# Adaptive-norm blocks mixing gated delta recurrence, latent attention and convolution

A Trainium2 kernel in Tile, and a series of changes to it. Each change is traced through the code, then its result is given.

Each layer normalizes token tiles, forms projections with split high and low float32r matmuls, runs a two-direction chunked recurrence and a softmax attention, and joins the branches in `finish`. Python generators are lanes of `sch`, which advances a modelled clock and so fixes the order in which instructions are written; dependencies between instructions follow that order. In attention, `a_max` and `a_shift` put the negated maximum into row 96 of `qt`. `a_scores` then writes exponentials into `probT`, `a_pv` accumulates values in `u["po"]` and sums in `vt[:, 5 + r]`, and `a_out` divides and stores to `bx_d`. SBUF tags such as "T5" and "P4" and eight PSUM banks are shared through a fixed number of slots.

## The inputs

The reference program's inputs, by name, type and shape:

~~~text
x: float32 [1, 1024, 1024]
c: float32 [1, 1024]
ctx: float32 [1, 256, 1024]
c_ctx: float32 [1024]
w_ada: float32 [2, 1024, 3072]
b_ada: float32 [2, 3072]
norm_g: float32 [2, 1024]
w_in: float32 [2, 1024, 3696]
gdn_conv: float32 [2, 5, 1536]
gdn_a_log: float32 [2, 2, 4]
gdn_dt_bias: float32 [2, 2, 4]
gdn_norm_g: float32 [2, 128]
mla_q_norm_g: float32 [2, 192]
mla_w_qb: float32 [2, 192, 384]
mla_kv_norm_g: float32 [2, 128]
mla_w_kvb: float32 [2, 128, 512]
conv_w: float32 [2, 3, 256]
w_out: float32 [2, 1024, 1024]
final_norm_g: float32 [1024]
~~~

## The kernel

This version passes the check below. Parts that the changes do not touch are left out, as marked.

~~~python
from contextlib import ExitStack
import concourse.bass as bass
import concourse.tile as tile
from concourse import mybir
from concourse._compat import with_exitstack
F32 = mybir.dt.float32
F32R = mybir.dt.float32r
ACTF = mybir.ActivationFunctionType
ALU = mybir.AluOpType
AX = mybir.AxisListType
D = 1024
KD = 8
NT = 10
NX = 8
TOK = 1280
EPS = 1e-6
O_Q, O_K, O_V, O_ZA, O_AB, O_ZB, O_H, O_BG, O_CG, O_ZC = 0, 512, 1024, 1536, 2048, 2416, 2672, 2928, 3184, 3440
N_AB = 368
C_ID, C_SUM, C_UP, C_LO, C_ONE, C_COS, C_SIN, C_END = 0, 128, 160, 288, 416, 544, 672, 800
GROUPS = ((0, 512), (512, 512), (1024, 256))
SEGS = ((0, 2, 1024), (1024, 1030, 256))
PADW = 1288
# ... lines 23 to 43 left out
):
    nc = tc.nc
    DEPTH = w_ada.shape[0]
    sb = ctx.enter_context(tc.tile_pool(name="sb", bufs=1))
    ps = ctx.enter_context(tc.tile_pool(name="ps", bufs=1, space=bass.MemoryType.PSUM))
    dr = ctx.enter_context(tc.tile_pool(name="dr", bufs=1, space=bass.MemoryType.DRAM))
    BUFS = {"B16": 7, "B4": 2, "W8": 2, "T5": 5, "P4": 4, "P2": 7, "sm": 4, "h5": 2, "br": 1, "st": 8}
    def st(shape, tag, dtype=F32, name=None):
        return sb.tile(shape, dtype, tag=tag, name=name or tag, bufs=BUFS[tag])
    def const(shape, name, dtype=F32):
        return sb.tile(shape, dtype, tag=name, name=name, bufs=1)
    def bank():
        return ps.tile([128, 512], F32, tag="b", name="bank", bufs=8)
    def dram(shape, name):
        return dr.tile(shape, F32, tag=name, name=name, bufs=1)
    V, A, P, T, S = nc.vector, nc.scalar, nc.gpsimd, nc.tensor, nc.sync
    def bc(ap, n):
        return ap.unsqueeze(2).to_broadcast([ap.shape[0], ap.shape[1], n])
    def split(raw, hi, lo, eng=V):
        A.activation(out=hi, in_=raw, func=ACTF.Copy)
        eng.tensor_tensor(out=lo, in0=raw, in1=hi.bitcast(F32), op=ALU.subtract)
    def copy_a(out, in_):
        A.activation(out=out, in_=in_, func=ACTF.Copy)
    def mm3(outp, pairs):
        n = len(pairs)
        for q, (lh, rh) in enumerate(pairs):
            ins = T.matmul(outp, lhsT=lh, rhs=rh, start=q == 0, stop=q == n - 1)
        return ins
    def queue_behind(ins, before):
        tc.add_manual_dep(ins.ins, before.ins.name, mybir.DependencyInfo(mybir.DependencyClass.NoSync, mybir.DependencyReason.DATA), reason="order")
    class Sched:
        def __init__(self):
            self.now = 0.0
            self.lanes = []
        def add(self, *gens):
            for g in gens:
                self.lanes.append([self.now, g])
        def pool(self, gens, width):
            it = iter(gens)
            def worker():
                for g in it:
                    yield from g
            self.add(*[worker() for _ in range(width)])
        def tick(self, dt):
            self.now += dt
            for lane in list(self.lanes):
                if lane[0] <= self.now:
                    d = next(lane[1], self)
                    if d is self:
                        self.lanes.remove(lane)
                    else:
                        lane[0] = self.now + (3.0 if d is None else d)
        def until(self, cond):
            n = 0
            while not cond():
                self.tick(1.0)
                n += 1
                assert n < 3000
    sch = Sched()
    class Flags(dict):
        def put(self, key, delay=0.0):
            self[key] = sch.now + delay
        def ok(self, *keys):
            return all(k in self and self[k] <= sch.now for k in keys)
    ccol = st([128, 2, KD], "sm", name="ccol")
    S.dma_start(out=ccol, in_=cvec)
# ... lines 110 to 144 left out
    LY = [dict(A2=const([128, 2, KD], f"A2{l}"), B2=const([128, 2, KD], f"B2{l}"), col=const([128, 102], f"col{l}"),
               gate=dram([2, D], f"gate_d{l}")) for l in range(DEPTH)]
    def vectors(l):
        S.dma_start(out=LY[l]["col"], in_=vecs[l])
    csum = cst[:, C_SUM:C_SUM + 32]
    class Ada:
        def __init__(self, l, thirds):
            self.l, self.thirds, self.y = l, thirds, LY[l]
            self.pc = None
        def load(self, third, q, k4, wa):
            c0 = third * 1024 + 256 * q
            S.dma_start(out=wa, in_=w_ada[self.l, 512 * k4:512 * k4 + 512, c0:c0 + wa.shape[2]].rearrange("(k p) f -> p k f", p=128))
        def mm(self, k4, wa, pm):
            for r in range(4):
                T.matmul(pm[32 * r:32 * r + 32, 0:256], lhsT=csl[:, 4 * k4 + r, :], rhs=wa[:, r, :],
                         start=k4 == 0, stop=k4 == 1, tile_position=(0, 32 * r))
        def bias(self, q):
            c0 = 2048 + 256 * q
            brow = st([2, 256], "br", name="brow")
            S.dma_start(out=brow, in_=b_ada[self.l, c0:c0 + 256].partition_broadcast(2))
            return brow
        def close(self, third, q, pm, brow=None):
            ms = st([128, 256], "sm", name="ms")
            copy_a(ms, pm[:, 0:256])
            yield 3.0
            pc = bank()
# ... lines 171 to 180 left out
            def row(c0):
                return cols[:, c0 + 2 * q:c0 + 2 * q + 2].unsqueeze(1).to_broadcast([128, 2, 2])
            V.tensor_tensor(out=out, in0=p3.rearrange("p b t -> p t b"), in1=row(78 + 8 * third), op=ALU.add)
            if third:
                V.scalar_tensor_tensor(out=out, in0=out, scalar=1.0, in1=row(60), op0=ALU.add, op1=ALU.mult)
        def lane(self):
            todo = [(t, q, k4) for t in self.thirds for q in range(4) for k4 in range(2)]
            def get(n):
                wa = st([128, 4, 256], "P4", name="wa")
                self.load(*todo[n], wa)
                return wa
            for n, (t, q, k4) in enumerate(todo):
                if k4 == 0:
                    brow = self.bias(q) if t == 2 else None
# ... lines 195 to 201 left out
    def x_src(l, i):
        if l:
            return xs_d[i]
        return x[0, i * 128:(i + 1) * 128, :] if i < NX else ctx_in[0, (i - NX) * 128:(i - NX + 1) * 128, :]
    def alloc_h(g):
        n = GROUPS[g][1]
        if g < 2:
            return tuple(st([128, KD, n], "B16", F32R, name=f"h_{w}") for w in ("hi", "lo"))
        hc = st([128, 2, KD, n], "B16", F32R, name="h_c")
        return hc[:, 0], hc[:, 1]
    def grp(i):
        return 0 if i < 4 else (1 if i < 8 else 2)
    def load_x(l, i):
        xt = st([128, D], "T5", name="xt")
        S.dma_start(out=xt, in_=x_src(l, i))
        return xt
    def x_norm(xt, dst=None, tag="P4"):
        s2 = st([128, 1], "st", name="s2")
        jk = st([128, D], tag, name="jk")
        A.activation(out=jk, in_=xt, func=ACTF.Square, accum_out=s2)
        P.tensor_scalar(s2, s2, 1.0 / D, EPS, ALU.mult, ALU.add)
        P.tensor_tensor(s2, s2, nhalf[:, 0:1], ALU.pow)
        dst = jk if dst is None else dst
        V.tensor_scalar(dst, xt, s2, None, ALU.mult)
        return dst
    def h_tile(l, i, xn, h):
        y = LY[l]
        t = 1 if i >= NX else 0
        off = i * 128 - GROUPS[grp(i)][0]
        for q in range(2):
            pt = bank()
            for k in range(4):
                T.transpose(pt[:, k * 128:(k + 1) * 128], xn[:, (4 * q + k) * 128:(4 * q + k + 1) * 128], ident)
            hm = st([128, 4, 128], "P2", name="hm")
            for k in range(4):
                kk = 4 * q + k
                A.activation(out=hm[:, k], in_=pt[:, k * 128:(k + 1) * 128], func=ACTF.Identity,
                             scale=y["A2"][:, t, kk:kk + 1], bias=y["B2"][:, t, kk:kk + 1])
            hi, lo = (w[:, 4 * q:4 * q + 4, off:off + 128] for w in h)
            V.tensor_copy(out=hi, in_=hm)
            V.tensor_tensor(out=lo, in0=hm, in1=hi.bitcast(F32), op=ALU.subtract)
            yield 1.0
# ... lines 244 to 246 left out
    def aw(n):
        t, hf, k4 = n // 4, (n // 2) % 2, n % 2
        ad.load(t, 2 * hf, k4, aws[2 * t + k4][:, :, 512 * hf:512 * hf + 512])
# ... lines 250 to 258 left out
    def load_w(l, c0):
        wr = st([128, KD, 128], "P4", name="wr")
        S.dma_start(out=wr, in_=w_blk[l, (c0 - (O_ZB - O_AB if c0 >= O_ZB else 0)) // 128])
        return wr
    def split_w(wr):
        w = st([128, 2, KD, 128], "W8", F32R, name="w")
        split(wr, w[:, 0], w[:, 1])
        return w
    for l in range(DEPTH):
# ... lines 268 to 270 left out
        wm, wmf = [], Flags()
        def load_mla(ahead=2):
            wm.extend(st([128, KD, N_AB], "B16", F32R, name=f"wm_{w}") for w in ("hi", "lo"))
            def get(k2):
                wr = st([128, 2, N_AB], "P4", name="wr")
                S.dma_start(out=wr, in_=w_ab[l, :, 2 * k2:2 * k2 + 2])
                return wr
# ... lines 278 to 284 left out
            wmf.put(0)
        def rope(dst, i, nh):
            x0, x1 = dst[..., 0::2], dst[..., 1::2]
            t = st([128, 4, 4, 16], "sm", name="rt")
# ... lines 289 to 316 left out
        def to_rows(src, slot):
            pr = bank()
            T.transpose(pr[0:80, 0:128], src, ident)
            rr = st([80, 128], "sm", name="rr")
            copy_a(rr, pr[0:80, 0:128])
            S.dma_start(out=row_d[slot], in_=rr)
# ... lines 323 to 364 left out
        def segs(n_tok):
            return [s for s in SEGS if s[0] < n_tok]
        def parts(n_tok):
            return [(g, t0, n, 2 + t0 if g < 2 else 1030) for g, (t0, n) in enumerate(GROUPS) if t0 < n_tok]
        class Block:
            def __init__(self, c0, n_tok, post0, post1=None):
                self.c0, self.n_tok, self.post0, self.post1 = c0, n_tok, post0, post1
                self.ps = {}
            def load(self):
                self.wr = load_w(l, self.c0)
            def split(self):
                self.w = split_w(self.wr)
            def mm(self, g):
# ... lines 378 to 384 left out
        def borders(pad):
            for a0, a1 in ((0, 2), (1026, 1030), (1286, 1288)):
                P.memset(pad[:, a0:a1], 0.0)
# ... lines 388 to 396 left out
        KQ = {}
        def kq(nm, h, i):
            if i < NX:
                return KQ[nm][0][:, h, i * 128:(i + 1) * 128]
            return KQ[nm][1][:, h, (i - NX) * 128:(i - NX + 1) * 128]
# ... lines 402 to 422 left out
            def src(i):
                if nm != "v":
                    return kq(nm, h, i)
                o = 2 + i * 128 if i < NX else 1030 + (i - NX) * 128
                return hold["acc"][:, o:o + 128]
# ... lines 428 to 460 left out
                    def bco_rows():
                        bt = st([128, 2, NT, 4], "h5", name="bt")
                        P.tensor_copy(out=bt, in_=bco.rearrange("p i (d h) -> p d i h", d=2))
                        yield 12.0
                        to_rows(bt.rearrange("p d i h -> p (d i h)"), 2)
                        prepped.put("rows", 4.0)
# ... lines 467 to 473 left out
        n_tok_a = n_act * 128
        def z_block(base, j, dst):
            hold = {}
            def post_g(b, g):
                t0, n = GROUPS[g]
                if "z" not in hold:
                    hold["z"] = st([128, TOK], "T5", name="zs")
                A.activation(out=hold["z"][:, t0:t0 + n], in_=b.ps[g][:, 0:n], func=ACTF.Silu)
                if t0 + n == n_tok_a:
                    S.dma_start(out=dst[j, :, 0:n_tok_a], in_=hold["z"][:, 0:n_tok_a])
            def post0(b):
                for g, _, _, _ in parts(n_tok_a):
                    post_g(b, g)
# ... lines 487 to 518 left out
        def prep(i):
# ... lines 520 to 524 left out
            E = st([128, 4, 128], "P2", name="E")
# ... lines 526 to 531 left out
            M = st([128, 4, 128], "P2", name="M")
# ... lines 533 to 542 left out
        def prep_q(i):
            E = st([128, 4, 128], "P2", name="Eq")
# ... lines 545 to 559 left out
        def base_inverse(bt, tiles):
# ... lines 561 to 571 left out
            L = st([128, 32, 32], "T5", name="L")
# ... lines 573 to 575 left out
            N = Mb
# ... lines 577 to 591 left out
        def merge(i, bt, tl):
            while not based.ok(bt):
                yield 1.0
            M = st([128, 4, 128], "P2", name="Mm")
# ... lines 596 to 599 left out
            Z = tt[:, 1024:1152].rearrange("p (h c) -> p h c", h=4)
            N = st([128, 2, 4, 128], "P4", name="N")
# ... lines 602 to 728 left out
        QA, Q = {}, {}
        def q_rows(g):
            t0, n = GROUPS[g]
            i0, m = t0 // 128, n // 128
            mqs = []
            for j in range(0, m, 2):
                mqs.append(st([128, 2, 192], "P2", name="mq"))
                S.dma_start(out=mqs[-1], in_=mla_d[i0 + j:i0 + j + 2, :, 0:192].rearrange("i p f -> p i f"))
            rot = None
            if g < 2:
                rot = st([128, 512], "P2", name="rot")
                S.dma_start(out=rot[64:128], in_=rot_in[:, t0:t0 + n])
            yield 3.0
            pt0, pt1 = bank(), bank()
            for j in range(m):
                T.transpose(pt0[:, j * 128:(j + 1) * 128], mqs[j // 2][:, j % 2, 0:128], ident)
                T.transpose(pt1[0:64, j * 128:(j + 1) * 128], mqs[j // 2][:, j % 2, 128:192], ident)
            qa = st([128, 2, 512], "T5", F32R, name="qa")
            qb = st([128, 512], "P2", F32R, name="qb")
            copy_a(qa[:, 0, 0:n], pt0[:, 0:n])
            copy_a(qb[0:64, 0:n], pt1[0:64, 0:n])
            V.tensor_tensor(out=qa[:, 1, 0:n], in0=pt0[:, 0:n], in1=qa[:, 0, 0:n].bitcast(F32), op=ALU.subtract)
            V.tensor_tensor(out=qb[64:128, 0:n], in0=pt1[0:64, 0:n], in1=qb[0:64, 0:n].bitcast(F32), op=ALU.subtract)
            QA[g] = (qa, qb, rot)
        def q_head(g, h):
            n = GROUPS[g][1]
            qa, qb, rot = QA[g]
            wq = qkv["wq"]
            pq = bank()[:, 0:n]
            mm3(pq, [(wq[:, 0, h], qa[:, 0, 0:n]), (wq[:, 0, h], qa[:, 1, 0:n]), (wq[:, 1, h], qa[:, 0, 0:n]),
                     (wq[:, 2, h], qb[:, 0:n]), (wq[:, 3, h], qb[:, 0:n])])
            qt = st([128, 2, 512], "P4", F32R, name="qt")
            hi, lo = qt[:, 0, 0:n], qt[:, 1, 0:n]
            w = 96 if rot is None else 64
            copy_a(hi[0:w], pq[0:w])
            V.tensor_tensor(out=lo[0:w], in0=pq[0:w], in1=hi[0:w].bitcast(F32), op=ALU.subtract)
            if rot is not None:
                r1 = st([128, 512], "P2", name="r1")
                r2 = st([128, 512], "P2", name="r2")
                V.tensor_tensor(out=r1[64:96], in0=pq[64:96], in1=rot[64:96], op=ALU.mult)
                V.tensor_tensor(out=r2[64:96], in0=pq[96:128], in1=rot[96:128], op=ALU.mult)
                P.tensor_tensor(r1[64:96], r1[64:96], r2[64:96], ALU.add)
                copy_a(hi[64:96], r1[64:96])
                P.tensor_tensor(lo[64:96], r1[64:96], hi[64:96].bitcast(F32), ALU.subtract)
            Q[g, h] = dict(qt=qt)
# ... lines 774 to 777 left out
        bl += [z_block(O_ZA, j, za_d) for j in range(2, 4)] + [z_block(O_ZB, j, zb_d) for j in range(2)]
        todo = [8, 9] * last + [i for i in range(NT) if i < NX or not last]
        def mla_next():
            i = todo.pop(0)
            mla_tile(i)
            sch.tick(3.7)
        def fill(cond):
            while not cond():
                if todo and wmf.ok(0) and hdone.ok(todo[0]):
                    mla_next()
                else:
                    sch.tick(1.0)
                    assert sch.now < 1e4, (l, todo, hdone, wmf)
        free = Flags()
        def adas():
            yield from Ada(l, (2,)).lane()
            if not last:
                yield from Ada(l + 1, (0, 1)).lane()
            free.put("ada")
        if l == 0:
            def x_lane(i):
# ... lines 799 to 801 left out
                yield 2.0
                if grp(i) not in hg:
                    hg[grp(i)] = alloc_h(grp(i))
                yield from h_tile(0, i, xt, hg[grp(i)])
                hdone.put(i, 1.0)
            ml = load_mla(4)
            x4.append(load_x(0, 1))
            next(ml)
            x4 += [load_x(0, i) for i in range(2, 4)]
            S.dma_start(out=cst[:, C_UP:C_END], in_=cst_in[:, C_UP:C_END])
            ends = []
            for t in (0, 1):
                for hf in range(2):
                    pms = [bank(), bank()]
                    for k4 in range(2):
# ... lines 817 to 819 left out
                        if k4 == 0:
                            for e in ends:
                                next(e, None)
                    ends = [ad.close(t, 2 * hf + j, pms[j]) for j in range(2)]
                    for e in ends:
                        next(e)
                    if t == 1 and hf == 0:
                        x_norm(x4[0], x4[0], "T5")
            for e in ends:
                next(e, None)
            next(ml)
            next(ml)
            hg[0] = alloc_h(0)
            for i in range(4):
                for j in ((1, 2), (3,), (), ())[i]:
                    x_norm(x4[j], x4[j], "T5")
                for _ in h_tile(0, i, x4[i], hg[0]):
                    next(ml, None)
                hdone.put(i)
                if i == 1:
                    for b in z2:
                        b.load()
                        b.split()
                if i == 2:
                    sch.pool([x_lane(j) for j in range(4, NT)], 2)
# ... lines 845 to 859 left out
        bl[1].load()
        if not last:
            for b in z2:
                b.mm(1)
                b.post_g(b, 1)
            fill(lambda: hdone.ok(8, 9))
        for q, b in enumerate(z2):
            g = parts(n_tok_a)[-1][0]
            b.mm(g)
            bl[q].split()
            b.post_g(b, g)
        bl[2].load()
        if not last:
            vectors(l + 1)
        fill(lambda: not todo)
        def start_prep_q():
            def lane():
                for i in range(n_act):
                    yield from prep_q(i)
                free.put("q")
            sch.add(lane())
        def start_prep():
            sch.pool([prep(i) for bt in batches for i in bt], 1)
        def start_base():
            def bases():
                for bt in range(3):
                    yield from base_inverse(bt, batches[bt])
            sch.add(bases())
        def start_merge():
            todo_m = list(merges)
            def worker(first):
                while todo_m:
                    if first or (len(based) == 3 and free.ok("ada", "q")):
                        yield from todo_m.pop(0)
                    else:
                        yield 1.0
            sch.add(worker(True), worker(False))
        def start_kv():
            sch.pool([kv_lane(i) for i in range(NT)], 3)
        sch.add(gates_())
        if last:
            sch.add(adas())
        run_blocks(bl, {4: start_prep, 5: start_base, 9: start_prep_q, 8: start_merge, 21: start_kv})
        sch.until(lambda: len(kvf) == NT)
        wk, ckv, pes = qkv["wk"], qkv["c"], qkv["pe"]
        kh = st([128, 4, 1024], "B16", F32R, name="kh")
        kl = st([128, 4, 1024], "B16", F32R, name="kl")
        kc = st([128, 2, 4, 256], "W8", F32R, name="kc")
        vt = st([128, 8, 512], "B16", name="vt")
        vx = vt[:, 0:5].rearrange("p a (b f) -> p (a b) f", b=2)
        def v_tile(i):
            cs = slice(i * 128, (i + 1) * 128)
            pv = bank()
            wv = wk[:, :, 256:512]
            mm3(pv[:, 0:256], ((ckv[0][:, cs], wv[:, 0]), (ckv[1][:, cs], wv[:, 0]), (ckv[0][:, cs], wv[:, 1])))
            copy_a(vx[:, i], pv[:, 0:256])
        def k_pair(h0):
            ws = wk[:, :, 64 * h0:64 * h0 + 128]
            for g in (2, 0, 1):
                t0, n = GROUPS[g]
                cs = slice(t0, t0 + n)
                pk = bank()
                mm3(pk[:, 0:n], ((ws[:, 0], ckv[0][:, cs]), (ws[:, 0], ckv[1][:, cs]), (ws[:, 1], ckv[0][:, cs])))
                for r in range(2):
                    h = h0 + r
                    hi, lo = (kh[:, h, cs], kl[:, h, cs]) if g < 2 else (kc[:, 0, h, :], kc[:, 1, h, :])
                    pr = pk[64 * r:64 * r + 64, 0:n]
                    copy_a(hi[0:64], pr)
                    V.tensor_tensor(out=lo[0:64], in0=pr, in1=hi[0:64].bitcast(F32), op=ALU.subtract)
                    copy_a(hi[64:97], pes[64:97, cs])
                    (V if h < 2 else P).tensor_tensor(out=lo[64:96], in0=pes[64:96, cs], in1=hi[64:96].bitcast(F32), op=ALU.subtract)
        def a_keys(g):
            return [8, 9] if g == 2 else list(range(NT))
        def key_tile(h, kt):
            if kt < NX:
                return kh[:, h, kt * 128:(kt + 1) * 128], kl[:, h, kt * 128:(kt + 1) * 128]
            return kc[:, 0, h, (kt - NX) * 128:(kt - NX + 1) * 128], kc[:, 1, h, (kt - NX) * 128:(kt - NX + 1) * 128]
        def a_max(u):
            g = u["g"]
            m = GROUPS[g][1] // 128
            nm = u["nm"] = st([128, 8], "st", name="nm")
            for j in range(m):
                for r in range(2):
                    h = 2 * u["pair"] + r
                    mx = st([128, 4], "st", name="mx")
                    for gk, (t0, n) in enumerate(GROUPS):
                        if g == 2 and gk < 2:
                            continue
                        pb = bank()
                        T.matmul(pb[:, 0:n], lhsT=Q[g, h]["qt"][0:96, 0, j * 128:(j + 1) * 128],
                                 rhs=kh[0:96, h, t0:t0 + n] if gk < 2 else kc[0:96, 0, h, :], start=True, stop=True)
                        V.tensor_reduce(mx[:, gk:gk + 1], pb[:, 0:n], AX.X, ALU.max)
                        if gk < 2:
                            yield
                    V.tensor_reduce(nm[:, r * m + j:r * m + j + 1], mx[:, 2 if g == 2 else 0:3], AX.X, ALU.max, negate=True)
                    yield
        def a_shift(u):
            m = GROUPS[u["g"]][1] // 128
            pn = bank()
            T.transpose(pn[0:2 * m, 0:128], u["nm"][:, 0:2 * m], ident)
            rw = st([8, 128], "h5", F32R, name="rw")
            copy_a(rw[0:2 * m], pn[0:2 * m, 0:128])
            for r, gh in enumerate(heads(u)):
                S.dma_start(out=Q[gh]["qt"][96:97, 0, 0:128 * m].bitcast(F32).rearrange("p (j t) -> p j t", j=m), in_=rw[r * m:(r + 1) * m].bitcast(F32))
        def a_scores(u, kts, filler):
            g, pair = u["g"], u["pair"]
            n = GROUPS[g][1]
            pts = [st([128, 2, 512], "T5", name="probT") for _ in range(2)]
            for kk, kt in enumerate(kts):
                for r in range(2):
                    h = 2 * pair + r
                    qt = Q[g, h]["qt"]
                    hi, lo = key_tile(h, kt)
                    pb = bank()[:, 0:n]
                    u["last"] = mm3(pb, [(hi[0:97], qt[0:97, 0, 0:n]), (hi[0:96], qt[0:96, 1, 0:n]), (lo[0:96], qt[0:96, 0, 0:n])])
                    A.activation(out=pts[r][:, kk, 0:n], in_=pb, func=ACTF.Exp)
                    sch.tick(0.0014 * n)
                    filler()
            return pts
        def a_pv(u, kts, pts, after=None):
            g, pair = u["g"], u["pair"]
            n = GROUPS[g][1]
            keys = a_keys(g)
            if "po" not in u:
                u["po"] = bank()
            with tc.high_priority(offset=400):
                for kk, kt in enumerate(kts):
                    for r in range(2):
                        hh = 2 * pair + r
                        ins = T.matmul(u["po"][64 * r:64 * r + 64, 0:n], lhsT=vx[:, kt, hh * 64:hh * 64 + 64], rhs=pts[r][:, kk, 0:n],
                                 start=kt == keys[0], stop=kt == keys[-1], tile_position=(0, 64 * r))
                        if after is not None:
                            queue_behind(ins, after)
            for r in range(2):
                acc = vt[:, 5 + r, 0:n]
                ab_ = [pts[r][:, kk, 0:n] for kk in range(2)]
                if kts[0] == keys[0]:
                    ins = [(ab_[0], ab_[1])]
                else:
                    ins = [(acc, ab_[0]), (acc, ab_[1])]
                for a0, a1 in ins:
                    if r:
                        P.tensor_tensor(acc, a0, a1, ALU.add)
                    else:
                        V.tensor_tensor(out=acc, in0=a0, in1=a1, op=ALU.add)
        def a_out(u):
            g, pair = u["g"], u["pair"]
            t0, n = GROUPS[g]
            zb = st([128, 512], "P2", name="zb")[:, 0:n]
            S.dma_start(out=zb, in_=zb_d[pair, :, t0:t0 + n])
            yield 1.5
            sm = bank()[:, 0:n]
            for r in range(2):
                T.matmul(sm[64 * r:64 * r + 64], lhsT=cst[:, C_ONE:C_ONE + 64], rhs=vt[:, 5 + r, 0:n], start=True, stop=True,
                         tile_position=(0, 64 * r))
            rc = vt[:, 7, 0:n]
            V.reciprocal(out=rc, in_=sm)
            V.tensor_tensor(out=rc, in0=u["po"][:, 0:n], in1=rc, op=ALU.mult)
            P.tensor_tensor(zb, zb, rc, ALU.mult)
            S.dma_start(out=bx_d[pair, :, t0:t0 + n], in_=zb)
        order = ([8, 9] + list(range(8)), [9, 8] + list(range(7, -1, -1)))
        ring = [st([128, 8, 4, 128], "B16", name=f"ring{q}") for q in range(2)]
        rpos = {"n": 0}
        def rslot():
            rpos["n"] = (rpos["n"] + 1) % 14
            return ring[rpos["n"] // 8][:, rpos["n"] % 8]
        seen = {}
        recurred = Flags()
        def recur(d):
            Sd = ring[1][:, 6 + d]
            def load(i):
                ld = {}
                for nm, src in (("vr", vr_d[i]), ("n", nn_d[i, :, d]), ("kt", kt_d[i])):
                    ld[nm] = rslot()
                    S.dma_start(out=ld[nm], in_=src)
                if i < n_act:
                    ld["qk"] = rslot()
                    S.dma_start(out=ld["qk"], in_=qk_d[i, :, d])
                    if i != order[d][0]:
                        ld["qd"] = rslot()
                        S.dma_start(out=ld["qd"], in_=row_d[1, i * 8 + g0:i * 8 + g0 + 4, :].partition_broadcast(128))
                return ld
            g0 = 4 * d
            nxt = None
            for s, i in enumerate(order[d]):
                if nxt is None:
                    while not merged.ok(i):
                        yield 1.0
                    nxt = load(i)
                    yield 3.0
                ld = nxt
                nxt = None
                need_o = i < n_act
                qd = ld.get("qd")
                X = ld["vr"]
                if s:
                    p3 = bank().rearrange("p (h f) -> p h f", h=4)
                    for h in range(4):
                        T.matmul(p3[:, h], lhsT=kq("k", h, i), rhs=Sd[:, h], start=True, stop=True)
                    for h in range(4):
                        V.scalar_tensor_tensor(out=X[:, h], in0=p3[:, h], scalar=negeg[:, i, g0 + h:g0 + h + 1], in1=X[:, h],
                                               op0=ALU.mult, op1=ALU.add)
                    if need_o:
                        qsrc = KQ["q"][0][:, :, i * 128:(i + 1) * 128] if i < NX else KQ["q"][1][:, :, (i - NX) * 128:(i - NX + 1) * 128]
                        P.tensor_tensor(qd, qd, qsrc, ALU.mult)
                    yield 2.8
                v3 = bank().rearrange("p (h f) -> p h f", h=4)
                for h in range(4):
                    T.matmul(v3[:, h], lhsT=ld["n"][:, h], rhs=X[:, h], start=True, stop=True)
                vd = st([128, 4, 128], "P2", name="vd")
                V.tensor_tensor(out=vd, in0=v3, in1=bc(bd[:, i, g0:g0 + 4], 128), op=ALU.mult)
                if need_o:
                    vv = ld["vr"]
                    for h in range(4):
                        A.activation(out=vv[:, h], in_=v3[:, h], func=ACTF.Copy, scale=bco[:, i, g0 + h:g0 + h + 1])
                yield 2.6
                d3 = bank().rearrange("p (h f) -> p h f", h=4)
                for h in range(4):
                    T.matmul(d3[:, h], lhsT=ld["kt"][:, h], rhs=vd[:, h], start=True, stop=True)
                if need_o:
                    o3 = bank().rearrange("p (h f) -> p h f", h=4)
                    for h in range(4):
                        if s:
                            T.matmul(o3[:, h], lhsT=qd[:, h], rhs=Sd[:, h], start=True, stop=False)
                        T.matmul(o3[:, h], lhsT=ld["qk"][:, h], rhs=vv[:, h], start=not s, stop=True)
                if s:
                    for h in range(4):
# ... lines 1087 to 1090 left out
                if need_o:
                    ot = st([128, 4, 128], "P2", name="ot")
                    if i in seen:
                        S.dma_start(out=ot, in_=o_d[i])
                        V.tensor_tensor(out=ot, in0=o3, in1=ot, op=ALU.add)
                    else:
                        copy_a(ot, o3)
                    S.dma_start(out=o_d[i], in_=ot)
                    seen[i] = True
                if s + 1 < NT and merged.ok(order[d][s + 1]):
                    nxt = load(order[d][s + 1])
                yield 2.0
            recurred.put(d)
        sch.add(recur(0), recur(1))
        units = [dict(g=g, pair=p) for g in qgs for p in range(2)]
        def heads(u):
            return [(u["g"], 2 * u["pair"] + r) for r in range(2)]
        def warm(u, vs):
            for g, h in heads(u):
                q_head(g, h)
            sch.tick(2.4)
            mg = a_max(u)
            for i in vs:
                for _ in range(2):
                    next(mg, None)
                v_tile(i)
                sch.tick(0.8)
            for _ in mg:
                sch.tick(0.25)
            a_shift(u)
        k_pair(0)
        sch.tick(1.7)
        sch.until(lambda: qgs[0] in QA)
        warm(units[0], range(8 if last else NT))
        k_pair(2)
        sch.tick(1.7)
        if last:
            for i in (8, 9):
                v_tile(i)
            sch.tick(0.8)
        else:
            warm(units[1], ())
            sch.add(q_rows(0))
        nu = len(units)
        wo = []
        gates = []
        wof = Flags()
        def load_wo():
            while not recurred.ok(0, 1):
                yield 1.0
            for nm, src in (("gate_x", LY[l]["gate"][0]), ("gate_c", final_norm_g if last else LY[l]["gate"][1])):
                gates.append(st([128, D], "B4", name=nm))
                S.dma_start(out=gates[-1], in_=src.partition_broadcast(128))
            for q in range(2):
                wh = st([128, KD, 512], "B16", F32R, name="wo_hi")
                wl = st([128, KD, 512], "B16", F32R, name="wo_lo")
                yield from load_wo_half(q, wh, wl)
                wo.append((wh, wl))
            wof.put(0, 3.0)
        def load_wo_half(q, wh, wl):
            for k in range(KD):
                wr = st([128, 512], "P2", name="wr")
                S.dma_start(out=wr, in_=w_out[l, 128 * k:128 * k + 128, 512 * q:512 * q + 512])
                yield 1.5
                split(wr, wh[:, k], wl[:, k], P)
                yield 1.5
        def finish(i):
            raw = st([128, KD, 128], "P4", name="raw")
            ot = st([128, 4, 128], "P2", name="ot2")
            za = st([128, 4, 128], "P2", name="za")
            S.dma_start(out=ot, in_=o_d[i])
            S.dma_start(out=raw[:, 4:6, :], in_=bx_d[:, :, i * 128:(i + 1) * 128].rearrange("b p t -> p b t"))
            S.dma_start(out=raw[:, 6:8, :], in_=cx_d[:, :, i * 128:(i + 1) * 128].rearrange("b p t -> p b t"))
            S.dma_start(out=za, in_=za_d[:, :, i * 128:(i + 1) * 128].rearrange("b p t -> p b t"))
            yield 3.0
            so = st([128, 4], "st", name="so")
            jk = st([128, 128], "h5", name="jk4")
            for h in range(4):
                A.activation(out=jk, in_=ot[:, h], func=ACTF.Square, accum_out=so[:, h:h + 1])
            V.scalar_tensor_tensor(out=so, in0=so, scalar=1.0 / 128, in1=s_2[:, :, i], op0=ALU.mult, op1=ALU.mult)
            P.tensor_scalar(so, so, 1.0, EPS, ALU.mult, ALU.add)
            P.tensor_tensor(so, so, nhalf[:, 0:4], ALU.pow)
            V.tensor_tensor(out=so, in0=so, in1=s_1[:, :, i], op=ALU.mult)
            V.tensor_tensor(out=ot, in0=ot, in1=bc(so, 128), op=ALU.mult)
            yield 3.0
            pt = bank()
            for h in range(4):
                T.transpose(pt[:, h * 128:(h + 1) * 128], ot[:, h], ident)
            V.scalar_tensor_tensor(out=raw[:, 0:4, :], in0=pt.rearrange("p (h f) -> p h f", h=4), scalar=col[:, 74:75], in1=za,
                                   op0=ALU.mult, op1=ALU.mult)
            mix = st([128, 2, KD, 128], "W8", F32R, name="mix")
            split(raw[:, 0:4], mix[:, 0, 0:4], mix[:, 1, 0:4])
            split(raw[:, 4:8], mix[:, 0, 4:8], mix[:, 1, 4:8], P)
            xt = load_x(l, i)
            done[i] = xt
            yield 3.5
            for q in range(2):
                pw = bank()
                wh, wl = wo[q]
                mm3(pw, [(mix[:, a_, k], w_[:, k]) for a_, w_ in ((0, wh), (1, wh), (0, wl)) for k in range(KD)])
                cs = slice(512 * q, 512 * q + 512)
                tm = st([128, 512], "P2", name="tm")
                V.tensor_tensor(out=tm, in0=pw, in1=gates[0 if i < NX else 1][:, cs], op=ALU.mult)
                V.tensor_tensor(out=xt[:, cs], in0=xt[:, cs], in1=tm, op=ALU.add)
                if last:
                    if q == 0:
                        sf = st([128, 2], "st", name="sf")
                    A.activation(out=tm, in_=xt[:, cs], func=ACTF.Square, scale=D ** -0.5, accum_out=sf[:, q:q + 1])
            if not last:
                S.dma_start(out=xs_d[i], in_=xt)
                return
            V.scalar_tensor_tensor(out=sf[:, 0:1], in0=sf[:, 0:1], scalar=EPS, in1=sf[:, 1:2], op0=ALU.add, op1=ALU.add)
            P.tensor_tensor(sf[:, 0:1], sf[:, 0:1], nhalf[:, 0:1], ALU.pow)
            for q in range(2):
                cs = slice(512 * q, 512 * q + 512)
                V.scalar_tensor_tensor(out=xt[:, cs], in0=xt[:, cs], scalar=sf[:, 0:1], in1=gates[1][:, cs], op0=ALU.mult, op1=ALU.mult)
                S.dma_start(out=out[0, i * 128:(i + 1) * 128, cs], in_=xt[:, cs])
        done, hdone, zpre = {}, Flags(), []
        fg = [finish(i) for i in act]
        hg.clear()
        def ahead(q):
            for lag in (2, 1, 0):
                if 0 <= q - lag < n_act:
                    next(fg[q - lag], None)
        def h_lane(i, nl):
            xn = x_norm(done[i], done[i] if i in act[6:9] else None)
            yield 2.0
            while grp(i) == 1 and not wof.ok(1):
                yield 1.0
            if grp(i) not in hg:
                hg[grp(i)] = alloc_h(grp(i))
            yield from h_tile(nl, i, xn, hg[grp(i)])
            hdone.put(i, 1.0)
        sch.add(load_wo())
        prev = None
        for x_, u in enumerate(units):
            keys = a_keys(u["g"])
            steps = [keys[q:q + 2] for q in range(0, len(keys), 2)]
            nxt = units[x_ + 1] if (1 if last else 2) <= x_ + 1 < nu else None
            if nxt:
                mg = a_max(nxt)
            def filler():
                if nxt and (len(steps) == 1 or 1 <= q <= 3):
                    for _ in range(6 if len(steps) == 1 else 2):
                        if next(mg, u) is not u:
                            sch.tick(0.25)
            for q, kts in enumerate(steps):
                if nxt and q == 0:
                    sch.until(lambda: nxt["g"] in QA)
                    for gh in heads(nxt):
                        q_head(*gh)
                    sch.tick(2.4)
                    if nxt["pair"] == 1 and nxt["g"] == 0:
                        sch.add(q_rows(1))
                if nxt and q == 4:
                    a_shift(nxt)
                pts = a_scores(u, kts, filler)
                if prev:
                    a_pv(*prev, after=u["last"])
                    if prev[0] is not u:
                        sch.add(a_out(prev[0]))
                        for gh in heads(prev[0]):
                            Q.pop(gh)
                    sch.tick(0.0035 * GROUPS[prev[0]["g"]][1])
                prev = (u, kts, pts)
                if nxt and len(steps) == 1:
                    for _ in mg:
                        pass
                    a_shift(nxt)
                if x_ == nu - 1 and q in (1, 3):
                    sch.until(lambda: len(recurred) == 2)
                    ahead(q // 2)
        a_pv(*prev)
        sch.add(a_out(prev[0]))
        Q.clear()
        ahead(2)
        sch.tick(1.8)
        sch.until(lambda: wof.ok(0))
        for q in range(3, n_act + 3):
            ahead(q)
            next(fg[q - 3], None)
            if q < n_act + 2:
                sch.tick(10.4)
            if last:
                continue
            if q > n_act:
                zpre.append(split_w(zr))
            if n_act <= q < n_act + 2:
                zr = load_w(l + 1, O_ZA + 128 * (q - n_act))
# ... lines 1280 to 1282 left out
_OUTS = [((1, 1024, 1024), 'float32')]
def _constants():
# ... lines 1285 to 1291 left out
    w = np.tile(np.arange(64), 16).astype(np.float32)
# ... lines 1293 to 1301 left out
def _layout(inputs):
# ... lines 1303 to 1311 left out
    rows[:, 76] = np.tile(inputs["mla_q_norm_g"][:, 128:192], (1, 2))
# ... lines 1313 to 1330 left out
def kernel(**inputs):
    import numpy as _np
    import concourse.bacc as _bacc
    import concourse.tile as _tile
    from concourse import mybir as _mybir
    from concourse.bass_utils import run_bass_kernel_spmd as _run
    nc = _bacc.Bacc("TRN2", target_bir_lowering=False, num_devices=1)
    arrays, args = {}, []
    for name, a in _layout(inputs).items():
        arrays[f"in_{name}_dram"] = a
        args.append(nc.dram_tensor(f"in_{name}_dram", a.shape, _mybir.dt.from_np(a.dtype), kind="ExternalInput").ap())
    for i, (shape, dtype) in enumerate(_OUTS):
        dt = _mybir.dt.from_np(_np.dtype(dtype))
        args.append(nc.dram_tensor(f"out_{i}_dram", shape, dt, kind="ExternalOutput").ap())
    with _tile.TileContext(nc, schedule_with_timeline_sim=True) as tc:
        kernel_body(tc, *args)
    r = _run(nc, [arrays], core_ids=[0])
    got = tuple(r.results[0][f"out_{i}_dram"] for i in range(len(_OUTS)))
    return got[0]
~~~

## The check

Each version is built for the chip and then run in the instruction-level simulator with its race detector on. The run must end, and the outputs must be finite and agree with the reference within bounds. A version can fail by a data race (a PSUM bank conflict among them), a semaphore race, a deadlock, NaN or inf, wrong values, a read of memory that it has not written, or a refusal by the build. The simulator fills memory that was never written with NaN and refuses most reads of bytes that still belong to an earlier tile. Tile gives a tile its slot at its first write; tiles of one tag take their slots in the order in which the code first writes them, while other ready work may be reordered; a deadlock over slots is found when the kernel is built.

## Change 1, to the kernel above

~~~diff
--- before.py
+++ after.py
@@ -67,10 +67,7 @@
     def mm3(outp, pairs):
         n = len(pairs)
         for q, (lh, rh) in enumerate(pairs):
-            ins = T.matmul(outp, lhsT=lh, rhs=rh, start=q == 0, stop=q == n - 1)
-        return ins
-    def queue_behind(ins, before):
-        tc.add_manual_dep(ins.ins, before.ins.name, mybir.DependencyInfo(mybir.DependencyClass.NoSync, mybir.DependencyReason.DATA), reason="order")
+            T.matmul(outp, lhsT=lh, rhs=rh, start=q == 0, stop=q == n - 1)
     class Sched:
         def __init__(self):
             self.now = 0.0
@@ -971,25 +968,22 @@
                     qt = Q[g, h]["qt"]
                     hi, lo = key_tile(h, kt)
                     pb = bank()[:, 0:n]
-                    u["last"] = mm3(pb, [(hi[0:97], qt[0:97, 0, 0:n]), (hi[0:96], qt[0:96, 1, 0:n]), (lo[0:96], qt[0:96, 0, 0:n])])
+                    mm3(pb, [(hi[0:97], qt[0:97, 0, 0:n]), (hi[0:96], qt[0:96, 1, 0:n]), (lo[0:96], qt[0:96, 0, 0:n])])
                     A.activation(out=pts[r][:, kk, 0:n], in_=pb, func=ACTF.Exp)
                     sch.tick(0.0014 * n)
                     filler()
             return pts
-        def a_pv(u, kts, pts, after=None):
+        def a_pv(u, kts, pts):
             g, pair = u["g"], u["pair"]
             n = GROUPS[g][1]
             keys = a_keys(g)
             if "po" not in u:
                 u["po"] = bank()
-            with tc.high_priority(offset=400):
-                for kk, kt in enumerate(kts):
-                    for r in range(2):
-                        hh = 2 * pair + r
-                        ins = T.matmul(u["po"][64 * r:64 * r + 64, 0:n], lhsT=vx[:, kt, hh * 64:hh * 64 + 64], rhs=pts[r][:, kk, 0:n],
-                                 start=kt == keys[0], stop=kt == keys[-1], tile_position=(0, 64 * r))
-                        if after is not None:
-                            queue_behind(ins, after)
+            for kk, kt in enumerate(kts):
+                for r in range(2):
+                    hh = 2 * pair + r
+                    T.matmul(u["po"][64 * r:64 * r + 64, 0:n], lhsT=vx[:, kt, hh * 64:hh * 64 + 64], rhs=pts[r][:, kk, 0:n],
+                             start=kt == keys[0], stop=kt == keys[-1], tile_position=(0, 64 * r))
             for r in range(2):
                 acc = vt[:, 5 + r, 0:n]
                 ab_ = [pts[r][:, kk, 0:n] for kk in range(2)]
@@ -998,16 +992,16 @@
                 else:
                     ins = [(acc, ab_[0]), (acc, ab_[1])]
                 for a0, a1 in ins:
-                    if r:
+                    if kts[-1] == keys[-1] and r == 0:
+                        V.tensor_tensor(out=acc, in0=a0, in1=a1, op=ALU.add)
+                    else:
                         P.tensor_tensor(acc, a0, a1, ALU.add)
-                    else:
-                        V.tensor_tensor(out=acc, in0=a0, in1=a1, op=ALU.add)
         def a_out(u):
             g, pair = u["g"], u["pair"]
             t0, n = GROUPS[g]
             zb = st([128, 512], "P2", name="zb")[:, 0:n]
             S.dma_start(out=zb, in_=zb_d[pair, :, t0:t0 + n])
-            yield 1.5
+            yield
             sm = bank()[:, 0:n]
             for r in range(2):
                 T.matmul(sm[64 * r:64 * r + 64], lhsT=cst[:, C_ONE:C_ONE + 64], rhs=vt[:, 5 + r, 0:n], start=True, stop=True,
@@ -1017,6 +1011,7 @@
             V.tensor_tensor(out=rc, in0=u["po"][:, 0:n], in1=rc, op=ALU.mult)
             P.tensor_tensor(zb, zb, rc, ALU.mult)
             S.dma_start(out=bx_d[pair, :, t0:t0 + n], in_=zb)
+            yield
         order = ([8, 9] + list(range(8)), [9, 8] + list(range(7, -1, -1)))
         ring = [st([128, 8, 4, 128], "B16", name=f"ring{q}") for q in range(2)]
         rpos = {"n": 0}
@@ -1062,7 +1057,7 @@
                     if need_o:
                         qsrc = KQ["q"][0][:, :, i * 128:(i + 1) * 128] if i < NX else KQ["q"][1][:, :, (i - NX) * 128:(i - NX + 1) * 128]
                         P.tensor_tensor(qd, qd, qsrc, ALU.mult)
-                    yield 2.8
+                    yield 3.4
                 v3 = bank().rearrange("p (h f) -> p h f", h=4)
                 for h in range(4):
                     T.matmul(v3[:, h], lhsT=ld["n"][:, h], rhs=X[:, h], start=True, stop=True)
@@ -1072,7 +1067,7 @@
                     vv = ld["vr"]
                     for h in range(4):
                         A.activation(out=vv[:, h], in_=v3[:, h], func=ACTF.Copy, scale=bco[:, i, g0 + h:g0 + h + 1])
-                yield 2.6
+                yield 3.0
                 d3 = bank().rearrange("p (h f) -> p h f", h=4)
                 for h in range(4):
                     T.matmul(d3[:, h], lhsT=ld["kt"][:, h], rhs=vd[:, h], start=True, stop=True)
@@ -1102,6 +1097,8 @@
                 yield 2.0
             recurred.put(d)
         sch.add(recur(0), recur(1))
+        in_order = tc.manual_schedule(engines={mybir.EngineType.PE})
+        in_order.__enter__()
         units = [dict(g=g, pair=p) for g in qgs for p in range(2)]
         def heads(u):
             return [(u["g"], 2 * u["pair"] + r) for r in range(2)]
@@ -1222,7 +1219,7 @@
             yield from h_tile(nl, i, xn, hg[grp(i)])
             hdone.put(i, 1.0)
         sch.add(load_wo())
-        prev = None
+        prev = ending = None
         for x_, u in enumerate(units):
             keys = a_keys(u["g"])
             steps = [keys[q:q + 2] for q in range(0, len(keys), 2)]
@@ -1246,9 +1243,13 @@
                     a_shift(nxt)
                 pts = a_scores(u, kts, filler)
                 if prev:
-                    a_pv(*prev, after=u["last"])
+                    if ending:
+                        next(ending)
+                        ending = None
+                    a_pv(*prev)
                     if prev[0] is not u:
-                        sch.add(a_out(prev[0]))
+                        ending = a_out(prev[0])
+                        next(ending)
                         for gh in heads(prev[0]):
                             Q.pop(gh)
                     sch.tick(0.0035 * GROUPS[prev[0]["g"]][1])
@@ -1261,9 +1262,13 @@
                     sch.until(lambda: len(recurred) == 2)
                     ahead(q // 2)
         a_pv(*prev)
-        sch.add(a_out(prev[0]))
+        ending = a_out(prev[0])
+        next(ending)
         Q.clear()
         ahead(2)
+        sch.tick(2.0)
+        next(ending)
+        in_order.__exit__(None, None, None)
         sch.tick(1.8)
         sch.until(lambda: wof.ok(0))
         for q in range(3, n_act + 3):
~~~

The change drops the priority and queue edges from `a_pv`, holds PE to code order over the attention section, moves most probability sums to GpSimd, and steps `a_out` by hand. Two things are to be checked: whether PE's code order lets every `bank()` and `probT` slot be released before a later write needs it, and whether each `a_out` reads `vt[:, 5 + r]` before the next unit's `a_pv` overwrites it.

With PE in code order, a PE instruction must not need PE work written after it, directly or through another engine. Each score bank filled by `mm3` is read at once by its `Exp`, and `a_max`, `q_head` and `v_tile` read their banks in the same call. In attention only `u["po"]` lives longer; `a_out` reads it before the next unit makes its own, so one bank of 8 is held and seven circulate. `a_scores` writes two `probT` tiles, and those of step s+1 precede `a_pv` of step s, so four are live. `q_rows(1)` is added after the last `q_head` of group 0, so one `qa` makes five, which is `BUFS["T5"]`. `a_pv` of step s precedes the scores of step s+2, so each slot is freed by work written before its next use.

At a unit's first step the `next(ending)` after `a_pv` only loads `zb`. At the following step `next(ending)` writes the ones-matmuls on `vt[:, 5 + r]` ahead of `a_pv(*prev)`, which writes `acc`. The final unit's second `next(ending)` has no later writer of `acc` to precede it. Every sum is read before its reuse.

Verdict: it passes the check.

Result: the version passed the check.

## Change 2, on top of change 1

~~~diff
--- before.py
+++ after.py
@@ -992,10 +992,7 @@
                 else:
                     ins = [(acc, ab_[0]), (acc, ab_[1])]
                 for a0, a1 in ins:
-                    if kts[-1] == keys[-1] and r == 0:
-                        V.tensor_tensor(out=acc, in0=a0, in1=a1, op=ALU.add)
-                    else:
-                        P.tensor_tensor(acc, a0, a1, ALU.add)
+                    P.tensor_tensor(acc, a0, a1, ALU.add)
         def a_out(u):
             g, pair = u["g"], u["pair"]
             t0, n = GROUPS[g]
~~~

The change issues every probability-sum addition in `a_pv` on GpSimd, including the last `r == 0` additions that ran on VectorE. Two things are to be checked: whether all operands of these additions, `acc` and the `pts` slices, lie in memory GpSimd can access, and whether the ones-matmul in `a_out` is ordered after the final addition into `vt[:, 5]`.

`acc` is `vt[:, 5 + r, 0:n]`, and `vt` and the `probT` tiles come from `st`, which allocates in pool `sb`, so all three operands of each addition are in SBUF. The Trainium skill's page on PSUM bars GpSimd from PSUM; the PSUM operands `sm` and `u["po"]` are still read by `V.reciprocal` and `V.tensor_tensor`. A five-step unit issues 1 + 4 × 2 = 9 additions per `r`. Consecutive ones touch the same partitions, and each waits on the previous write of `acc` through the tracked dependency.

The last additions into `vt[:, 5]` are written in the `a_pv` of the unit's last step. The first `next(ending)` after it issues only the `zb` load, and the ones-matmul is written later, by the second `next(ending)`. That matmul reads bytes GpSimd wrote earlier in code order, so PE waits for the addition. What the addition needs, `Exp` results and earlier accesses of `acc`, is all written before it, so the wait ends. `a_pv(*prev)`, the next writer of `acc`, follows the matmul.

Verdict: it passes the check.

Result: the version passed the check.

## Change 3, on top of change 1

~~~diff
--- before.py
+++ after.py
@@ -910,9 +910,14 @@
             wv = wk[:, :, 256:512]
             mm3(pv[:, 0:256], ((ckv[0][:, cs], wv[:, 0]), (ckv[1][:, cs], wv[:, 0]), (ckv[0][:, cs], wv[:, 1])))
             copy_a(vx[:, i], pv[:, 0:256])
+        def key_rope():
+            for dst, r0, w in ((kh, 64, 33), (kl, 0, 32)):
+                S.dma_start(out=dst[64:64 + w].bitcast(F32), in_=pes[r0:r0 + w, 0:1024].bitcast(F32).unsqueeze(1).to_broadcast([w, 4, 1024]))
+            for q, (r0, w) in enumerate(((64, 33), (0, 32))):
+                S.dma_start(out=kc[64:64 + w, q].bitcast(F32), in_=pes[r0:r0 + w, 1024:1280].bitcast(F32).unsqueeze(1).to_broadcast([w, 4, 256]))
         def k_pair(h0):
             ws = wk[:, :, 64 * h0:64 * h0 + 128]
-            for g in (2, 0, 1):
+            for g in (0, 1, 2):
                 t0, n = GROUPS[g]
                 cs = slice(t0, t0 + n)
                 pk = bank()
@@ -922,9 +927,13 @@
                     hi, lo = (kh[:, h, cs], kl[:, h, cs]) if g < 2 else (kc[:, 0, h, :], kc[:, 1, h, :])
                     pr = pk[64 * r:64 * r + 64, 0:n]
                     copy_a(hi[0:64], pr)
-                    V.tensor_tensor(out=lo[0:64], in0=pr, in1=hi[0:64].bitcast(F32), op=ALU.subtract)
-                    copy_a(hi[64:97], pes[64:97, cs])
-                    (V if h < 2 else P).tensor_tensor(out=lo[64:96], in0=pes[64:96, cs], in1=hi[64:96].bitcast(F32), op=ALU.subtract)
+                    if r:
+                        kr = st([128, 512], "P2", name="kr")[0:64, 0:n]
+                        copy_a(kr, pr)
+                        P.tensor_tensor(lo[0:64], kr, hi[0:64].bitcast(F32), ALU.subtract)
+                    else:
+                        V.tensor_tensor(out=lo[0:64], in0=pr, in1=hi[0:64].bitcast(F32), op=ALU.subtract)
+                yield
         def a_keys(g):
             return [8, 9] if g == 2 else list(range(NT))
         def key_tile(h, kt):
@@ -958,9 +967,21 @@
             copy_a(rw[0:2 * m], pn[0:2 * m, 0:128])
             for r, gh in enumerate(heads(u)):
                 S.dma_start(out=Q[gh]["qt"][96:97, 0, 0:128 * m].bitcast(F32).rearrange("p (j t) -> p j t", j=m), in_=rw[r * m:(r + 1) * m].bitcast(F32))
+        def a_sums(u, kts, pts, rs=(0, 1)):
+            n = GROUPS[u["g"]][1]
+            keys = a_keys(u["g"])
+            for r in rs:
+                acc = vt[:, 5 + r, 0:n]
+                ab_ = [pts[r][:, kk, 0:n] for kk in range(2)]
+                for a0, a1 in [(ab_[0], ab_[1])] if kts[0] == keys[0] else [(acc, ab_[0]), (acc, ab_[1])]:
+                    if kts[-1] == keys[-1] and r == 0:
+                        V.tensor_tensor(out=acc, in0=a0, in1=a1, op=ALU.add)
+                    else:
+                        P.tensor_tensor(acc, a0, a1, ALU.add)
         def a_scores(u, kts, filler):
             g, pair = u["g"], u["pair"]
             n = GROUPS[g][1]
+            first = kts[0] == a_keys(g)[0]
             pts = [st([128, 2, 512], "T5", name="probT") for _ in range(2)]
             for kk, kt in enumerate(kts):
                 for r in range(2):
@@ -1149,7 +1170,7 @@
                 wr = st([128, 512], "P2", name="wr")
                 S.dma_start(out=wr, in_=w_out[l, 128 * k:128 * k + 128, 512 * q:512 * q + 512])
                 yield 1.5
-                split(wr, wh[:, k], wl[:, k], P)
+                split(wr, wh[:, k], wl[:, k], V)
                 yield 1.5
         def finish(i):
             raw = st([128, KD, 128], "P4", name="raw")
@@ -1220,10 +1241,11 @@
             hdone.put(i, 1.0)
         sch.add(load_wo())
         prev = ending = None
+        aheads = []
         for x_, u in enumerate(units):
             keys = a_keys(u["g"])
             steps = [keys[q:q + 2] for q in range(0, len(keys), 2)]
-            nxt = units[x_ + 1] if (1 if last else 2) <= x_ + 1 < nu else None
+            nxt = units[x_ + 1] if x_ + 1 < nu else None
             if nxt:
                 mg = a_max(nxt)
             def filler():
@@ -1237,33 +1259,33 @@
                     for gh in heads(nxt):
                         q_head(*gh)
                     sch.tick(2.4)
-                    if nxt["pair"] == 1 and nxt["g"] == 0:
-                        sch.add(q_rows(1))
+                    if nxt["pair"] == 1 and nxt["g"] + 1 in qgs:
+                        sch.add(q_rows(nxt["g"] + 1))
                 if nxt and q == 4:
                     a_shift(nxt)
                 pts = a_scores(u, kts, filler)
                 if prev:
-                    if ending:
-                        next(ending)
-                        ending = None
                     a_pv(*prev)
                     if prev[0] is not u:
-                        ending = a_out(prev[0])
                         next(ending)
                         for gh in heads(prev[0]):
                             Q.pop(gh)
                     sch.tick(0.0035 * GROUPS[prev[0]["g"]][1])
+                if q == 0:
+                    a_sums(u, kts, pts)
+                if q == len(steps) - 1:
+                    ending = a_out(u)
+                    next(ending)
                 prev = (u, kts, pts)
                 if nxt and len(steps) == 1:
                     for _ in mg:
                         pass
                     a_shift(nxt)
-                if x_ == nu - 1 and q in (1, 3):
+                if (x_, q) in (((nu - 1, 1), (nu - 1, 3)) if last else ((nu - 3, 3), (nu - 2, 0))):
                     sch.until(lambda: len(recurred) == 2)
-                    ahead(q // 2)
+                    ahead(len(aheads))
+                    aheads.append(q)
         a_pv(*prev)
-        ending = a_out(prev[0])
-        next(ending)
         Q.clear()
         ahead(2)
         sch.tick(2.0)
~~~

The change adds `key_rope` and `a_sums`, makes `k_pair` a generator without its rope copies, and retimes `a_out`, `ahead` and the preparation of the next unit. Two things are to be checked: whether `vt[:, 5 + r]` holds exactly one unit's complete sum when `a_out` reads it, and whether all rows of `kh`, `kl` and `kc` are written before `a_max` and `a_scores` read them.

`a_sums` writes `acc` after `next(ending)` has read the earlier unit's sum, and `a_pv` of step 0 rewrites the same `ab_[0]` plus `ab_[1]`, so each `a_out` reads one complete sum. `k_pair` now holds a `yield`, so the bare `k_pair(0)` and `k_pair(2)` write no keys. The build stops on tag "P4" with 4 slots.

When not `last`, the final four units are groups 0 and 1, five steps each. At (nu - 3, 3) `ahead(0)` asks for `raw`, which takes one slot of unit nu-3's finished `qt` pair. In unit nu-2, `q_head` for unit nu-1 takes the other; its second `qt` finds 2 + 1 + 1 = 4 held.

In step 1 the fourth `next(mg)`, after two score tiles, writes the `r` = 1 matmul on that missing `qt`. PE, in code order, stops there. Behind it lie the scores that free unit nu-2's pair, those of unit nu-1, and the transposes of `ahead(2)` that `raw` needs. No slot can be freed.

Verdict: it deadlocks.

Result: the version deadlocked.

~~~text
DeadlockException: Deadlock detected!
Tile brow_10092 (needed by I-10093, InstDMACopy from kernel.py::161) is waiting for a slot of tag 'br' of pool 'sb' (bufs=1); all of that tag's slots are held by brow_9920.
Tile qt_7607 (needed by I-7608, InstActivation from kernel.py::66) is waiting for a slot of tag 'P4' of pool 'sb' (bufs=4); all of that tag's slots are held by qt_6931, qt_6947, qt_7591, raw_7536.
If the tiles on a line above must be live at the same time, raise bufs= for their tag or give some of them another tag.
  line 1372, in kernel: with _tile.TileContext(nc, schedule_with_timeline_sim=True) as tc:
~~~
